# A change to a kernel

A Trainium2 kernel in raw Bass. Each change is traced through the code before it is run; then its result is given, and at the end why.

## The inputs

From the reference program:

~~~python
D_MODEL = 1024
BATCH = 1
SEQ = 128
DEPTH = 2
DEC_BATCH = 1
DEC_SEQ = 256
PAST_LEN = 128
GRID_W = 64
N_BRANCH = 4
BRANCH_W = D_MODEL // 4
POOL_GROUPS = 4
POOL_GC = BRANCH_W // POOL_GROUPS
POOL_WINDOWS = (2, 4, 8, 16)
DA_HEADS = 4
DA_HD = BRANCH_W // DA_HEADS
DA_D = DA_HD // 2
FT_GROUPS = 4
FT_GC = BRANCH_W // FT_GROUPS
MLA_HEADS = 4
MLA_NOPE = 64
MLA_ROPE = 32
MLA_V = 64
MLA_QK = MLA_NOPE + MLA_ROPE
Q_LORA = 192
KV_LORA = 128
FFN_HIDDEN = 2816
CONV_W = 3
ROPE_BASE = 10000.0
EPS = 1e-6
Q_BLOCK = 128
GATE_COLS = N_BRANCH * D_MODEL
POOL_COLS = BRANCH_W
DA_COLS = 3 * DA_HEADS * DA_HD
FT_COLS = BRANCH_W
MLA_COLS = Q_LORA + KV_LORA + MLA_ROPE
IN_COLS = GATE_COLS + POOL_COLS + DA_COLS + FT_COLS + MLA_COLS
IN_SPLITS = [GATE_COLS, GATE_COLS + POOL_COLS, GATE_COLS + POOL_COLS + DA_COLS,
             GATE_COLS + POOL_COLS + DA_COLS + FT_COLS]
kernel_name = 'hybrid_diffusion_prefix_trunk_step'
~~~

The reference program's inputs, by name, type and shape:

~~~text
x_prompt: float32 [1, 128, 1024]
x_sample: float32 [1, 256, 1024]
c: float32 [1, 1024]
c_ctx: float32 [1024]
cache_diff_k: float32 [1, 2, 128, 4, 64]
cache_diff_v: float32 [1, 2, 128, 4, 64]
cache_mla_ckv: float32 [1, 2, 128, 128]
cache_mla_krope: float32 [1, 2, 128, 32]
w_ada: float32 [2, 1024, 6144]
b_ada: float32 [2, 6144]
g_norm1: float32 [2, 1024]
g_norm2: float32 [2, 1024]
w_in: float32 [2, 1024, 5728]
pool_w: float32 [2, 4, 64, 64]
pool_scale: float32 [2, 256]
diff_qnorm: float32 [2, 32]
diff_knorm: float32 [2, 32]
diff_lambda: float32 [2, 4, 32]
diff_subln: float32 [2, 64]
mla_qa_norm: float32 [2, 192]
w_uq: float32 [2, 192, 384]
mla_kv_norm: float32 [2, 128]
w_ukv: float32 [2, 128, 512]
mla_qnorm: float32 [2, 96]
mla_knorm: float32 [2, 96]
w_branch: float32 [2, 4, 256, 1024]
w_out: float32 [2, 1024, 1024]
w_up: float32 [2, 1024, 5632]
conv_w: float32 [2, 3, 5632]
conv_b: float32 [2, 5632]
w_down: float32 [2, 2816, 1024]
~~~

## The kernel

This version passes the check below. Parts that the changes do not touch are left out, as marked.

~~~python
import math
from contextlib import ExitStack
import concourse.bass as bass
from concourse import mybir
F32 = mybir.dt.float32
F32R = mybir.dt.float32r
ACT = mybir.ActivationFunctionType
ALU = mybir.AluOpType
AX = mybir.AxisListType.X
P = 128
D = 1024
KD = D // P
DEPTH = 2
CTX, LAT, PAST = 128, 256, 128
L0 = CTX
TOK = CTX + LAT
GRID_W = 64
HEADS = 4
HD = 64
DAD = 32
QKW = 96
NOPE, ROPE, VW = 64, 32, 64
QL, KVL = 192, 128
FFN = 2816
FB = FFN // P
# ... lines 26 to 29 left out
U_MIX, U_GATE, U_BR, U_OUT, U_UP, U_DN = 13, 32, 8, 8, 2 * FB, 3 * KD
G0 = U_MIX
# ... lines 32 to 54 left out
ADA_TAIL = (0, 0)
MOD_STEP = {17: 3}
# ... lines 57 to 62 stand in the diff
SPLIT_ORDER = (0, 1, 4, 5, 2, 3, 6, 7)
SQUARES = 5
# ... lines 65 to 72 left out
for _name, _w in (("g1", 8), ("g2", 8), ("b_ada", ADA), ("conv_w", 3 * 2 * FB), ("conv_b", 2 * FB),
# ... lines 74 to 76 left out
                  ("w_ukv", HEADS * (NOPE + VW)), ("pool_w", 2 * P)):
# ... lines 78 to 80 left out
SQUARED = ("q0", "q1", "k0", "k1", "cq", "ckv", "cqr")
CCOL = {n: (i * P, (i + 1) * P) for i, n in enumerate(("ones", "ident", "ones32", "ones64"))}
CCOL["dft"] = (4 * P, 6 * P)
CCOL["cos"] = (6 * P, 8 * P)
CCOL["sin"] = (8 * P, 10 * P)
CW = 10 * P
ROTATE = [j ^ 8 for j in range(32)]
TP_C, TP_L = 0, 4 * CTX
TF_C = TP_L + 4 * 2 * LAT
TF_L = TF_C + 2 * CTX
TW = TF_L + 2 * 2 * LAT
HC = 2 * PAST + HEADS * HD + PAST + PAST
# ... lines 93 to 96 left out
def half(h):
    return slice(h % 2 * NOPE, h % 2 * NOPE + NOPE)
class Links:
    def __init__(self, eng, sem):
        self.eng, self.sem, self.n = eng, sem, 0
    def __call__(self, ins):
        self.n += 1
        return ins.then_inc(self.sem, 1)
    def wait(self, but=0):
        self.eng.wait_ge(self.sem, self.n - but)
def program(nc, stream, start_w, ada_w, start_ada, params, caches, consts, time_consts, x_in, cond,
            y_out, k_out, v_out, ckv_out, krope_out):
    ctx = ExitStack()
    with ctx:
        def tile(name, width, offset, dt=F32, parts=P):
            offset = -(-offset // 32) * 32
            return nc.alloc_sbuf_tensor_at(name, [parts, width], dt, offset=offset), offset + 4 * width
        def sem(name):
            return ctx.enter_context(nc.semaphore(name))
# ... lines 116 to 134 left out
        cn, o = tile("consts", CW, o)
        ca, o = tile("cached", HC, o)
        wide_t, o = tile("wide", KD * TOK, o)
        mod_t, o = tile("mod", ADA * 2, o)
        sc1_t, o = tile("scale1", 2 * KD, o)
        sc2_t, o = tile("scale2", 2 * KD, o)
        cond_t, o = tile("cond", 2 * KD, o)
        conds_t, o = tile("cond_silu", STRIP * KD, o)
        lamp_t, o = tile("lam_prod", 2 * DAD, o)
        sm, o = tile("small", 24, o)
        top = o
        gate_a, o = tile("gates_a", PREP_GATES * TOK, top)
        tail = o
        tc, o = tile("time_consts", TW, tail)
        rs_at = -(-o // 32) * 32
        rs_t, o = tile("rstd", 4 * (TOK + PAST), o)
        z_t, o = tile("pool_z", 3 * 2 * P, o)
# ... lines 152 to 158 left out
        val_t, o = tile("val", 3 * HEADS * HD, o)
        vm_t, o = tile("mla_val", 4 * HEADS * VW, o)
        att = o
        pj_t, o = tile("proj", len(PJ) * TOK, att)
        qm_t, o = tile("mla_q", HEADS * TOK, o)
        km_t, o = tile("mla_k", HEADS * TOK, o)
        kmp_t, o = tile("mla_k_past", HEADS * PAST, o)
        pt_t, o = tile("probs_t", 384, o)
        rt_t, rt_end = tile("rope_tmp", 2 * LAT, nc.sbuf_usable_end - 4 * 2 * LAT - 32)
        assert o <= rt_end - 4 * 2 * LAT and rt_end <= nc.sbuf_usable_end, (o, nc.sbuf_usable_end)
        brh_t, o = tile("branch_hi", 6 * TOK, att, F32R)
        brl_t, _ = tile("branch_lo", 8 * TOK, first_at, F32R)
# ... lines 171 to 183 left out
        o, free = top, []
        for end in (rs_at, val_at):
# ... lines 186 to 201 left out
        x, ahi, alo, wide = blocks(x_t), blocks(ahi_t), blocks(alo_t), blocks(wide_t)
        mhi, mlo, br, pj = blocks(mhi_t), blocks(mlo_t), blocks(br_t), blocks(pj_t)
        brl, brh = blocks(brl_t), blocks(brh_t)
        ghi, glo = blocks(ghi_t), blocks(glo_t)
        qm, km, kmp = blocks(qm_t), blocks(km_t), blocks(kmp_t, PAST)
        val, vm = blocks(val_t, HEADS * HD), blocks(vm_t, HEADS * VW)
        conds = blocks(conds_t, STRIP)
        condx = lamp_t[:, 0:2 * KD].rearrange("p (k c) -> p k c", c=2)
        heada = blocks(heada_t, UNIT)
        mod, sc1, sc2 = blocks(mod_t, 2), blocks(sc1_t, 2), blocks(sc2_t, 2)
        gated = [wide[:, 0:4, :], wide[:, 4:8, :], late[:, 0:4, :], late[:, 4:8, :]]
        msum = blocks(ms_t)
        branch_hi = [brh[:, SPLIT_ORDER.index(b)] if b < 6 else ahi[:, b] for b in range(8)]
# ... lines 215 to 218 left out
        rs = blocks(rs_t, TOK + PAST)
# ... lines 220 to 223 left out
        zz, fa = blocks(z_t, 2 * P), blocks(fa_t, 4 * P)
# ... lines 225 to 230 left out
        def pc(name, a=0, b=None, p0=0, p1=P):
            lo, hi = PCOL[name]
            return par[p0:p1, lo + a:(hi if b is None else lo + b)]
# ... lines 234 to 239 stand in the diff
        raw_loaded = [sem(f"raw_loaded{s}") for s in range(SLOTS)]
        ada_loaded = [sem(f"ada_loaded{s}") for s in range(2)]
        norm_ada_loaded = [sem(f"norm_ada_loaded{n}") for n in range(2)]
        hole_ada_loaded = [sem(f"hole_ada_loaded{n}") for n in range(2)]
        shift_ready, gate2_ready = sem("shift_ready"), sem("gate2_ready")
        start_ada_loaded = [sem(f"start_ada_loaded{n}") for n in range(START_ADA)]
        start_w_loaded = [sem(f"start_w_loaded{j}") for j in range(KD)]
        start_w_hi, start_w_lo, start_shift = sem("start_w_hi"), sem("start_w_lo"), sem("start_shift")
        start_read = sem("start_read")
        start_sq_act, start_sq_dve, start_sq_sum = sem("start_sq_act"), sem("start_sq_dve"), sem("start_sq_sum")
        x_loaded = [sem(f"x_loaded{h}") for h in range(2)]
        cond_loaded, ones_loaded, consts_loaded, head_par_loaded, par_loaded = (
            sem(n) for n in ("cond_loaded", "ones_loaded", "consts_loaded", "head_par_loaded",
                           "par_loaded"))
        tc_loaded, stored, y_stored = sem("tc_loaded"), sem("stored"), sem("y_stored")
        hi_ready, lo_ready, unit_done, ada_done = sem("hi_ready"), sem("lo_ready"), sem("unit_done"), sem("ada_done")
        act_own, dve_own, pool_own = sem("act_own"), sem("dve_own"), sem("pool_own")
        cond_exp, cond_ready, eps_ready = sem("cond_exp"), sem("cond_ready"), sem("eps_ready")
        sq_ready, sq_summed, ss_done, rstd_ready, norm_full, norm_hi, norm_lo = (
            sem(n) for n in ("sq_ready", "sq_summed", "ss_done", "rstd_ready", "norm_full", "norm_hi", "norm_lo"))
        mod_read = sem("mod_read")
        mix_out, gate_ready = sem("mix_out"), sem("gate_ready")
        lam_prod, lam_exp = sem("lam_prod_ready"), sem("lam_exp")
        psq, pss, prs = sem("prep_sq"), sem("prep_ss"), sem("prep_rstd")
# ... lines 264 to 269 stand in the diff
        tm1_done, tm1_out, tm2_done, tm2_out = sem("tm1_done"), sem("tm1_out"), sem("tm2_done"), sem("tm2_out")
        scores_done, nm_ready, exp_done, probs_ready, turned, turned_out, av_done, av_out = (
            sem(n) for n in ("scores_done", "negmax_ready", "exp_done", "probs_ready", "turned", "turned_out",
                             "av_done", "av_out"))
        subsq, subss, subrs, sub_out = sem("sub_sq"), sem("sub_ss"), sem("sub_rstd"), sem("sub_out")
        br_hi, br_lo = sem("branch_hi"), sem("branch_lo")
        br_done, gated_ready, merged_ready, mrg_hi, mrg_lo = (
            sem(n) for n in ("branch_done", "gated_ready", "merged_ready", "merged_hi", "merged_lo"))
        x1_ready, x2_ready = sem("x1_ready"), sem("x2_ready")
        tap1, conv_g, conv_v, mlp_tanh, mlp_full, mlp_hi, mlp_lo = (
            sem(n) for n in ("tap1", "conv_gate", "conv_val", "mlp_tanh", "mlp_full", "mlp_hi", "mlp_lo"))
        FROM = 1
        block = ctx.enter_context(nc.Block())
        @block.sync
        def _(sp):
# ... lines 285 to 299 left out
            for h in range(2):
                c0, c1 = h * KD // 2 * TOK, (h + 1) * KD // 2 * TOK
# ... lines 302 to 429 left out
        def _(act):
            def A(out, in_, func, **kw):
                return nc.scalar.activation(out, in_, func, **kw)
# ... lines 433 to 446 left out
            for l in range(DEPTH):
                def split(u, i=0):
                    n = l * UNITS + i * SLOTS + u - SKIP
                    s = n % SLOTS
                    act.wait_ge(raw_loaded[s], 16 * (n // SLOTS + 1))
                    if n >= SLOTS:
                        act.wait_ge(unit_done, FROM + SKIP + n - SLOTS + 1)
                    A(whi[s][:, :], raw[s][:, :], ACT.Copy).then_inc(hi_ready, 1)
                def rstds(items, after={}):
                    for i in range(len(items) + 1):
                        if i < len(items):
                            out, ss, width, ready, (semaphore, count) = items[i]
                            act.wait_ge(semaphore, count)
                            own(A(out, ss, ACT.Ln, scale=1.0 / width, bias=EPSC[0:out.shape[0]]))
                        if i >= 1:
                            out, ready = items[i - 1][0], items[i - 1][3]
                            own.wait(1 if i < len(items) else 0)
                            A(out, out, ACT.Exp, scale=-0.5).then_inc(ready, 1)
                        if i in after:
                            after[i]()
                def norm(n):
# ... lines 468 to 471 left out
                    A(rsn, rsn, ACT.Exp, scale=-0.5).then_inc(rstd_ready, 1)
                    if n == 0 and l > 0:
                        act.wait_ge(shift_ready, l)
                    for k in range(KD):
# ... lines 476 to 479 left out
                        for a, e, c in RANGES:
                            ins = A(ahi[:, k, a:e], wide[:, k, a:e], ACT.Identity, bias=shift[:, k, c:c + 1])
                        ins.then_inc(norm_hi, 1)
                def start_high(j):
                    act.wait_ge(start_w_loaded[j], 16)
                    A(start_hi[j][:, :], start_raw[j][:, :], ACT.Copy).then_inc(start_w_hi, 1)
                norm(0)
# ... lines 487 to 499 stand in the diff
                        rows = QKW if name == "cqr" else P
                        b = u if u < (3 if l else SKIP) else u % 2
                        A(pj[0:rows, PJ[name], :], bank[b][0:rows, 0:TOK], ACT.Copy).then_inc(mix_out, 1)
                    elif name == "v0":
                        A(val[:, 0:2, :], bank[u % 2][:, :].rearrange("p (t c) -> p t c", t=2), ACT.Copy).then_inc(mix_out, 1)
                    else:
                        A(val[:, 2, :], bank[u % 2][:, 0:2 * P], ACT.Copy).then_inc(mix_out, 1)
                    if name in SQUARED:
# ... lines 508 to 515 stand in the diff
                    if g < PREP_GATES:
                        A(gates[g], bank[u % 2][:, 0:TOK], ACT.Copy).then_inc(gate_ready, 1)
                    else:
# ... lines 519 to 526 stand in the diff
                        gate(1)
                        split(G0 + 4)
                    act.wait_ge(uq_done, l * HEADS + h + 1)
# ... lines 530 to 575 stand in the diff
                    act.wait_ge(av_done, FROM + l * STEPS // 2 + i // 2)
                    n = P if (i // 4) % 3 == 0 else 3 * P
                    A(pts[i % 2][:, 0:n], bank[4][:, 0:n], ACT.Copy).then_inc(turned_out, 1)
                def split_branch(n):
                    b = SPLIT_ORDER[n]
                    A(branch_hi[b], br[:, b, :], ACT.Copy).then_inc(br_hi, 1)
                for i in range(STEPS):
# ... lines 583 to 588 left out
                    for m in range(maps):
                        ins = A(exps[:, i % 2, m, 0:n], bank[score_bank(i, m)][:, 0:n], ACT.Exp,
                                scale=DAD ** -0.5 if i < 12 else QKW ** -0.5,
# ... lines 592 to 594 left out
                    if 2 <= i < 6:
                        if i == 2:
                            act.wait_ge(tm2_out, (l + 1) * 4)
# ... lines 598 to 642 left out
                for i in range(FB // 2):
                    for j in range(2):
# ... lines 645 to 650 left out
                        for m in range(2):
                            col = i * 4 + 2 * j + m
                            A(f[:, m, :], bank[2 * j + m][:, 0:TOK], ACT.Identity,
                              scale=pc("conv_w", 2 * FB + col, 2 * FB + col + 1),
# ... lines 655 to 676 left out
        def _(dve):
# ... lines 678 to 701 left out
            for l in range(DEPTH):
                def split(u, i=0):
                    n = l * UNITS + i * SLOTS + u - SKIP
                    s = n % SLOTS
                    dve.wait_ge(hi_ready, n + 1)
                    V.tensor_tensor(wlo[s][:, :], raw[s][:, :], whi[s][:, :].bitcast(F32), ALU.subtract).then_inc(lo_ready, 1)
                def low(out, full, high):
                    return V.tensor_tensor(out, full, high.bitcast(F32), ALU.subtract)
                def modulation(at, q):
                    b, c0 = mod_bank(at, q)
# ... lines 712 to 729 left out
                def norm(n):
                    scale, shift = (sc1, mod[:, 0:8, :]) if n == 0 else (sc2, mod[:, 24:32, :])
# ... lines 732 to 751 left out
                def start_norm(j):
                    c0 = j * 2 * STRIP
# ... lines 754 to 789 left out
                def lambdas():
# ... lines 791 to 795 left out
                    V.reduce_sum(small[:, 4:6], lp, AX).then_inc(lam_prod, 1)
# ... lines 797 to 799 left out
                    own(V.tensor_tensor(NEGLAM, NEGLAM, pc("lam_init"), ALU.subtract))
                    own(V.tensor_tensor(GSUB, pc("subln"), pc("one_minus_init"), ALU.mult))
                for u in range(1 if l else SKIP + 1, U_MIX):
                    split(u + 2)
                    if u == U_MIX - 4:
# ... lines 805 to 813 stand in the diff
                            own.wait()
                        for i, (n0, n1) in enumerate((("q0", "q1"), ("k0", "k1"))):
                            dve.wait_ge(da_normed, l * 4 + 2 * i + 2)
                            dve.wait_ge(da_roped, FROM + l * 2 + i)
                            xs = pj[:, PJ[n0]:PJ[n1] + 1, L0:TOK]
                            tmp = rt_t[:, :].rearrange("p (b t) -> p b t", b=2)
                            own(V.stream_shuffle(tmp, xs, ROTATE))
                            own.wait()
                            own(V.tensor_tensor(tmp, tmp, cc("sin").unsqueeze(1).to_broadcast([P, 2, LAT]), ALU.mult))
# ... lines 823 to 832 stand in the diff
                r = pj[0:NOPE, PJ["cqr"], :]
                V.scalar_tensor_tensor(r, r, pc("qa_b", p1=NOPE), rs_t[0:NOPE, 4 * TOK:5 * TOK], ALU.mult, ALU.mult
                                       ).then_inc(ckv_normed, 1)
                split(G0 + 2)
                split(G0 + 3)
                split(G0 + 4)
                dve.wait_ge(mix_out, (l + 1) * U_MIX)
                src = pj[NOPE:QKW, PJ["cqr"], :].unsqueeze(1).to_broadcast([ROPE, HEADS, TOK])
# ... lines 841 to 858 stand in the diff
                    if i < 2:
                        dve.wait_ge(uq_normed, (l + 1) * HEADS)
                    else:
                        dve.wait_ge(uk_normed, (l + 1) * 5)
                    xs = t[NOPE:QKW, h:h + 2, L0:TOK]
                    dve.wait_ge(mla_roped, FROM + l * 4 + i)
                    tmp = rt_t[NOPE:QKW, :].rearrange("p (b t) -> p b t", b=2)
                    own(V.stream_shuffle(tmp, xs, ROTATE))
                    own.wait()
                    own(V.tensor_tensor(tmp, tmp, cc("sin", NOPE, QKW).unsqueeze(1).to_broadcast([ROPE, 2, LAT]), ALU.mult))
# ... lines 869 to 888 stand in the diff
                    V.tensor_copy(br[:, n:n + 2, c0:c0 + P],
                                  bank[5][:, 0:2 * P].rearrange("p (b t) -> p b t", b=2)).then_inc(av_out, 1)
                def low_branch(n):
                    b = SPLIT_ORDER[n]
                    dve.wait_ge(br_hi, l * 8 + n + 1)
                    low(brl[:, b, :], br[:, b, :], branch_hi[b]).then_inc(br_lo, 1)
                def maxima(i):
# ... lines 896 to 902 left out
                    V.tensor_scalar(small[:, c + 2:c + 2 + maps], small[:, c:c + maps],
                                    -(DAD if i < 12 else QKW) ** -0.5, None, ALU.mult).then_inc(nm_ready, 1)
                for i in range(STEPS):
# ... lines 906 to 923 left out
                    if maps == 2:
# ... lines 925 to 927 left out
                        V.scalar_tensor_tensor(a0, exps[:, i % 2, 1, 0:n], ri[:, 1:2], a0, ALU.mult, ALU.add).then_inc(probs_ready, 1)
                    else:
                        V.tensor_scalar(a0, a0, ri[:, 0:1], None, ALU.mult).then_inc(probs_ready, 1)
                    if i == 18:
                        dve.wait_ge(av_out, FROM + l * 6 + 3)
                        for b in range(2):
# ... lines 934 to 939 stand in the diff
                    split(G0 + PREP_GATES + i + 2)
                split(B0 + 2)
                def merged_low(d):
                    dve.wait_ge(mrg_hi, l * KD + d + 1)
                    V.scalar_tensor_tensor(mlo[:, d, :], msum[:, d % 4, :], 0.5, mhi[:, d, :].bitcast(F32),
                                           ALU.mult, ALU.subtract).then_inc(mrg_lo, 1)
                for d, n in BRANCH:
# ... lines 947 to 956 left out
                    V.scalar_tensor_tensor(gated[d % GATED][:, n, :], gates[n * KD + d], 1.0,
                                           bank[branch_bank[4 * d + n]][:, 0:TOK],
                                           ALU.add, ALU.mult).then_inc(gated_ready, 1)
# ... lines 960 to 1029 left out
        def _(pe):
            T = nc.tensor
            def modulate(w, c):
                at, q, k = ADA_ORDER[c]
                b, c0 = mod_bank(at, q)
# ... lines 1035 to 1060 left out
            for l in range(DEPTH):
# ... lines 1062 to 1075 left out
                def group(u, banks, hi, lo, wait, lag=0):
                    half = KD // 2
                    outs = [bank[b][:, 0:TOK] for b in banks]
# ... lines 1079 to 1144 left out
                def values(u):
                    unit_ready(u)
                    unit_ready(u + 1)
                    half = KD // 2
                    for t, c0 in enumerate(TILES):
                        if t != 1:
                            pe.wait_ge(mix_out, l * U_MIX + u - 1 + t // 2 if l or t else 1)
                        out = bank[(u + t // 2) % 2][:, (t % 2) * 2 * P:(t % 2) * 2 * P + 2 * P]
                        for k in range(KD):
# ... lines 1154 to 1157 left out
                            ins = T.matmul(out, lw, wh[:, k % half, :], start=False, stop=k == KD - 1)
                            if t == 2 and k in (half - 1, KD - 1):
                                ins.then_inc(unit_done, 1)
                for u in range(3 if l else SKIP, U_MIX):
                    if MIX[u] == "v0":
                        values(u)
# ... lines 1164 to 1172 stand in the diff
                    if l == 0 and MIX[u] != "v1" and u + (MIX[u] == "v0") in MIX_ADA:
                        c = HEAD + 2 * MIX_ADA.index(u + (MIX[u] == "v0"))
                        ring_ada(c, c + 2)
                def gate(g):
                    u = G0 + g
                    unit_ready(u)
                    if g < 2:
                        pe.wait_ge(mix_out, (l + 1) * U_MIX - 1 + g)
                    else:
                        pe.wait_ge(gate_ready, l * U_GATE + g - 1)
                    dense(bank[u % 2][:, 0:TOK], u, range(KD), HI, LO).then_inc(unit_done, 1)
                gate(0)
                pe.wait_ge(mod_read, FROM + 6 * l + 3)
                pe.wait_ge(psq, l * 7 + 7)
                T.matmul(bank[7][:, 0:TOK], cc("ones"), wide[:, 5, :], start=True, stop=True).then_inc(pss, 1)
# ... lines 1188 to 1194 stand in the diff
                             start=True, stop=False)
# ... lines 1196 to 1243 stand in the diff
                        ins = T.matmul(bank[2 + t // 2][:, c:c + P], pj[:, PJ["xa0"] + b, c0:c0 + P],
# ... lines 1245 to 1263 stand in the diff
                                 tc[:, TF_C + q * CTX:TF_C + (q + 1) * CTX], start=q == 0, stop=q == 1)
                    for t in range(2):
                        for q in range(2):
                            c = TF_L + (q * 2 + t) * LAT
# ... lines 1268 to 1275 stand in the diff
                    if i >= 1:
                        pe.wait_ge(exp_done, l * STEPS + i)
                    rows = [slice(r * DAD, (r + 1) * DAD) for r in range(4)]
                    qs = [pj[r, PJ["q0"] + b, q0:q0 + P] for r in rows]
# ... lines 1280 to 1305 left out
                def weigh(i):
# ... lines 1307 to 1311 left out
                    for k, t in enumerate(blocks_of):
                        for h in (h0, h0 + 1):
# ... lines 1314 to 1319 left out
                            else:
                                v = ca[:, 256 + h * HD:256 + (h + 1) * HD]
                            ins = T.matmul(out, v, pt[h % 2][:, k, :], start=k == 0, stop=k == len(blocks_of) - 1)
# ... lines 1323 to 1333 stand in the diff
                        pe.wait_ge(subsq, l + 1)
                        for b in range(2):
                            T.matmul(bank[(6, 3)[b]][:, 0:TOK], cc("ones64"), wide[:, b, :], start=True, stop=True).then_inc(subss, 1)
                    gate(PREP_GATES + i)
# ... lines 1338 to 1404 left out
def _constants():
    import numpy as np
    f = np.float32
    cn = np.zeros((P, CW), f)
    def put(name, a):
        cn[:a.shape[0], CCOL[name][0]:CCOL[name][0] + a.shape[1]] = a
    put("ident", np.eye(P))
    put("ones", np.ones((P, P)))
    put("ones32", np.kron(np.eye(4), np.ones((32, 32))))
    put("ones64", np.kron(np.eye(2), np.ones((64, 64))))
    j = np.arange(HD)
    ang = 2 * np.pi * np.outer(j, j) / HD
    put("dft", np.concatenate([np.kron(np.eye(2), np.cos(ang)), np.kron(np.eye(2), np.sin(ang))], 1))
    half = 8
    inv = (np.float32(10000.0) ** (-np.arange(half, dtype=f) / f(half))).astype(f)
    t = np.arange(LAT)
    for name, fn in (("cos", np.cos), ("sin", np.sin)):
# ... lines 1422 to 1424 left out
        put(name, np.tile(np.concatenate([s * rows, rows, s * cols, cols]), (4, 1)))
# ... lines 1426 to 1442 left out
def kernel(**inputs):
# ... lines 1444 to 1455 left out
    for l in range(DEPTH):
# ... lines 1457 to 1480 left out
        def put(name, a):
            a = np.asarray(a)
            par[l, :a.shape[0], PCOL[name][0]:PCOL[name][0] + a.shape[1]] = a
# ... lines 1484 to 1489 left out
        put("qn", np.tile(w["diff_qnorm"][l], 4)[:, None])
        put("kn", np.tile(w["diff_knorm"][l], 4)[:, None])
        put("subln", np.tile(w["diff_subln"][l], 2)[:, None])
# ... lines 1493 to 1519 left out
    cn, tc = _constants()
# ... lines 1521 to 1523 left out
    outs = {"y_out": (P, KD * TOK), "k_out": (DEPTH, P, 2 * CTX), "v_out": (DEPTH, CTX, 256),
# ... lines 1525 to 1529 left out
    got = run_bass_kernel_spmd(nc, [arrays], core_ids=[0]).results[0]
# ... lines 1531 to 1535 left out
    ckv = np.asarray(got["ckv_out"]).transpose(0, 2, 1).reshape(1, DEPTH, CTX, KVL)
    kr = np.asarray(got["krope_out"]).transpose(0, 2, 1).reshape(1, DEPTH, CTX, ROPE)
    return tuple(np.ascontiguousarray(a) for a in (y_prompt, y_sample, k, v, ckv, kr))
~~~

## The check

Each version is built for the chip and then run in the instruction-level simulator with its race detector on. The run must end, and the outputs must be finite and agree with the reference within bounds. A version can fail by a data race, a semaphore race, a deadlock, NaN or inf, wrong values, a read of memory that it has not written, or a refusal by the build. The simulator fills memory that was never written with NaN and refuses most reads of bytes that still belong to an earlier tile.

## Change 1, to the kernel above

~~~diff
--- before.py
+++ after.py
@@ -57,6 +57,8 @@
 STRIP = 32
 PREP_GATES = 8
 SCORE_BANK = (2, 3, 6, 7)
+UQ_BANK, UK_BANK = (3, 2, 6, 7), (2, 6, 7, 4)
+FOURIER_BANK, POOL_BANK = (5, 2, 6), (3, 7)
 STEPS = 24
 MIX = ["xa0", "xa1", "q0", "q1", "k0", "k1", "xc0", "xc1", "v0", "v1", "cq", "ckv", "cqr"]
 PJ = {n: i for i, n in enumerate(("xa0", "xa1", "xc0", "xc1", "q0", "q1", "k0", "k1", "cq", "ckv", "cqr"))}
@@ -234,6 +236,14 @@
         def cc(name, p0=0, p1=P, a=0, b=None):
             lo, hi = CCOL[name]
             return cn[p0:p1, lo + a:(hi if b is None else lo + b)]
+        def strip(g):
+            return slice(32 * g, 32 * g + 32)
+        def head_sums():
+            return cc("ones32").rearrange("p (h c) -> p c h", h=4)[:, 0:8, :]
+        def head_spread(g):
+            return cn[strip(g), CCOL["ident"][0] + 32 * g:CCOL["ident"][0] + 32 * g + 4].unsqueeze(2).to_broadcast([32, 4, 32])
+        def row_spread(g):
+            return cn[strip(g), CCOL["ident"][0] + 32 * g:CCOL["ident"][0] + 32 * g + 1].to_broadcast([32, QKW])
         bank = [ctx.enter_context(nc.psum_tensor(f"bank{i}", [P, 512], F32)) for i in range(8)]
         RANGES = ((0, CTX, 0), (L0, TOK, 1))
         TILES = (0, L0, L0 + P)
@@ -264,6 +274,7 @@
         da_normed, ckv_normed, da_roped = sem("da_normed"), sem("ckv_normed"), sem("da_roped")
         uq_done, uq_out, uqsq, uqss, uqrs, uq_normed = (
             sem(n) for n in ("uq_done", "uq_out", "uq_sq", "uq_ss", "uq_rstd", "uq_normed"))
+        da_spread, uq_spread, uk_spread = sem("da_spread"), sem("uq_spread"), sem("uk_spread")
         uk_done, uk_out, kr_copied, uksq, ukss, ukrs, uk_normed = (
             sem(n) for n in ("uk_done", "uk_out", "kr_copied", "uk_sq", "uk_ss", "uk_rstd", "uk_normed"))
         vm_done, vm_out, mla_roped = sem("vm_done"), sem("vm_out"), sem("mla_roped")
@@ -487,13 +498,14 @@
                 if l == 0:
                     for u in range(SKIP, SKIP + 3):
                         split(u)
-                outs = [rs_t[:, i * TOK:(i + 1) * TOK] for i in range(5)] + [z_t[:, 0:TOK]]
                 for u in range(U_MIX):
                     if u >= (1 if l else SKIP + 1):
                         split(u + 2)
                     if u == U_MIX - 4:
                         act.wait_ge(lam_prod, l + 1)
                         A(small[:, 6:8], small[:, 4:6], ACT.Exp).then_inc(lam_exp, 1)
+                    if u == U_MIX - 3:
+                        rstds([(rs_t[:, 0:TOK], bank[2][:, 0:TOK], DAD, prs, (pss, l * 3 + 1))])
                     act.wait_ge(unit_done, FROM + l * UNITS + u + 1)
                     name = MIX[u]
                     if name in PJ:
@@ -508,8 +520,6 @@
                         i, rows = SQUARED.index(name), NOPE if name == "cqr" else P
                         act.wait_ge(mix_out, l * U_MIX + u + 1)
                         A(wide[0:rows, i, :], pj[0:rows, PJ[name], :], ACT.Square).then_inc(psq, 1)
-                    if u == U_MIX - 3:
-                        rstds([(outs[i], bank[2 + i][:, 0:TOK], DAD, prs, (pss, l * 6 + i + 1)) for i in range(4)])
                 def gate(g):
                     u = G0 + g
                     act.wait_ge(unit_done, FROM + l * UNITS + u + 1)
@@ -519,8 +529,8 @@
                         A(gates[g], bank[u % 2][:, 0:TOK], ACT.Tanh, scale=0.5).then_inc(gate_ready, 1)
                 split(G0 + 2)
                 gate(0)
-                rstds([(outs[i], bank[2 + i][:, 0:TOK], (QL, KVL)[i - 4], prs, (pss, l * 6 + 10 - i))
-                       for i in (5, 4)])
+                rstds([(z_t[:, 0:TOK], bank[7][:, 0:TOK], KVL, prs, (pss, l * 3 + 2)),
+                       (rs_t[:, 4 * TOK:5 * TOK], bank[6][:, 0:TOK], QL, prs, (pss, l * 3 + 3))])
                 split(G0 + 3)
                 for h in range(HEADS):
                     if h == 0:
@@ -530,46 +540,42 @@
                     A(qm[0:QKW, h, :], bank[4 + h][0:QKW, 0:TOK], ACT.Copy).then_inc(uq_out, 1)
                 act.wait_ge(uq_out, (l + 1) * HEADS)
                 A(wide[0:QKW, 0:4, :], qm[0:QKW, :, :], ACT.Square).then_inc(uqsq, 1)
+                act.wait_ge(tm1_done, l * 5 + 1)
+                A(zz[:, 0:2, :], bank[2][:, :].rearrange("p (t c) -> p t c", t=2), ACT.Copy).then_inc(tm1_out, 1)
+                act.wait_ge(tm1_done, l * 5 + 2)
+                A(zz[:, 2, :], bank[3][:, 0:2 * P], ACT.Copy).then_inc(tm1_out, 1)
                 gate(2)
                 split(G0 + 5)
-                rstds([(rs[0:QKW, h, 0:TOK], bank[4 + h][0:QKW, 0:TOK], QKW, uqrs, (uqss, l * HEADS + h + 1))
-                       for h in range(HEADS)])
+                rstds([(rs_t[:, TOK:2 * TOK], bank[4][:, 0:TOK], QKW, uqrs, (uqss, l + 1))])
+                act.wait_ge(vm_done, l * 2 + 1)
+                A(vm[:, 0:2, :], bank[3][:, :].rearrange("p (t c) -> p t c", t=2), ACT.Copy).then_inc(vm_out, 1)
+                act.wait_ge(uk_out, l * 5 + 1)
+                act.wait_ge(kr_copied, (l + 1) * 2)
+                A(wide_t[0:QKW, 4 * TOK:4 * TOK + 512], kmp_t[0:QKW, :], ACT.Square).then_inc(uksq, 1)
                 gate(3)
                 split(G0 + 6)
-                act.wait_ge(vm_done, l * 2 + 1)
-                A(vm[:, 0:2, :], bank[3][:, :].rearrange("p (t c) -> p t c", t=2), ACT.Copy).then_inc(vm_out, 1)
                 act.wait_ge(uk_out, (l + 1) * 5)
-                act.wait_ge(kr_copied, (l + 1) * 2)
                 A(wide[0:QKW, 0:4, :], km[0:QKW, :, :], ACT.Square).then_inc(uksq, 1)
-                A(wide_t[0:QKW, 4 * TOK:4 * TOK + 512], kmp_t[0:QKW, :], ACT.Square).then_inc(uksq, 1)
                 gate(4)
                 split(G0 + 7)
-                act.wait_ge(uq_normed, (l + 1) * HEADS)
-                rstds([(rs_t[0:QKW, h * TOK:(h + 1) * TOK], bank[4 + h][0:QKW, 0:TOK], QKW, ukrs, (ukss, l * 5 + h + 1))
-                       for h in range(HEADS)]
-                      + [(rs_t[0:QKW, 4 * TOK:4 * TOK + 512], bank[2][0:QKW, :], QKW, ukrs, (ukss, l * 5 + 5))])
+                rstds([(rs_t[:, 2 * TOK:3 * TOK], bank[4][:, 0:TOK], QKW, ukrs, (ukss, l * 2 + 1)),
+                       (rs_t[0:QKW, 4 * TOK:4 * TOK + 512], bank[5][0:QKW, :], QKW, ukrs, (ukss, l * 2 + 2))])
                 act.wait_ge(vm_done, l * 2 + 2)
                 A(vm[:, 2:4, :], bank[3][:, :].rearrange("p (t c) -> p t c", t=2), ACT.Copy).then_inc(vm_out, 1)
                 gate(5)
                 split(G0 + 8)
-                act.wait_ge(prs, (l + 1) * 6)
-                act.wait_ge(ckv_normed, l + 1)
-                for t in range(3):
-                    act.wait_ge(tm1_done, l * 5 + 1 + t)
-                    A(fa[:, t, :], bank[4 + t][:, :], ACT.Copy).then_inc(tm1_out, 1)
-                act.wait_ge(tm1_done, l * 5 + 4)
-                A(zz[:, 0:2, :], bank[2][:, :].rearrange("p (t c) -> p t c", t=2), ACT.Copy).then_inc(tm1_out, 1)
-                act.wait_ge(tm1_done, l * 5 + 5)
-                A(zz[:, 2, :], bank[3][:, 0:2 * P], ACT.Copy).then_inc(tm1_out, 1)
                 gate(6)
                 split(G0 + 9)
+                for t in range(3):
+                    act.wait_ge(tm1_done, l * 5 + 3 + t)
+                    A(fa[:, t, :], bank[FOURIER_BANK[t]][:, :], ACT.Copy).then_inc(tm1_out, 1)
                 for b in range(2):
                     act.wait_ge(tm2_done, l * 4 + b + 1)
-                    A(br[:, b, :], bank[2 + b][:, 0:TOK], ACT.Copy, scale=pc("pool_scale", b, b + 1)).then_inc(tm2_out, 1)
+                    A(br[:, b, :], bank[POOL_BANK[b]][:, 0:TOK], ACT.Copy, scale=pc("pool_scale", b, b + 1)).then_inc(tm2_out, 1)
+                gate(7)
                 for b in range(2):
                     act.wait_ge(tm2_done, l * 4 + b + 3)
                     A(br[:, 4 + b, :], bank[4 + b][:, 0:TOK], ACT.Copy).then_inc(tm2_out, 1)
-                gate(7)
                 tanhs()
                 def turn_out(i):
                     act.wait_ge(turned, l * STEPS + i + 1)
@@ -805,9 +811,9 @@
                         lambdas()
                     if u == U_MIX - 2:
                         for i, (name, gain) in enumerate((("q0", "qn"), ("q1", "qn"), ("k0", "kn"), ("k1", "kn"))):
-                            dve.wait_ge(prs, l * 6 + i + 1)
+                            dve.wait_ge(da_spread, l * 4 + i + 1)
                             r = pj[:, PJ[name], :]
-                            V.scalar_tensor_tensor(r, r, pc(gain), rs_t[:, i * TOK:(i + 1) * TOK], ALU.mult, ALU.mult).then_inc(da_normed, 1)
+                            V.scalar_tensor_tensor(r, r, pc(gain), bank[2 + i][:, 0:TOK], ALU.mult, ALU.mult).then_inc(da_normed, 1)
                     if u == U_MIX - 1:
                         if l == 0:
                             modulation(0, 2)
@@ -823,10 +829,10 @@
                             own(V.tensor_tensor(xs, xs, cc("cos").unsqueeze(1).to_broadcast([P, 2, LAT]), ALU.mult))
                             own.wait()
                             V.tensor_tensor(xs, xs, tmp, ALU.add).then_inc(da_roped, 1)
-                dve.wait_ge(prs, l * 6 + 5)
+                dve.wait_ge(prs, l * 3 + 2)
                 r = pj[:, PJ["ckv"], :]
                 own(V.scalar_tensor_tensor(r, r, pc("kvn"), z_t[:, 0:TOK], ALU.mult, ALU.mult))
-                dve.wait_ge(prs, l * 6 + 6)
+                dve.wait_ge(prs, l * 3 + 3)
                 r = pj[:, PJ["cq"], :]
                 own(V.scalar_tensor_tensor(r, r, pc("qa_a"), rs_t[:, 4 * TOK:5 * TOK], ALU.mult, ALU.mult))
                 own.wait()
@@ -841,18 +847,18 @@
                 V.tensor_copy(km[NOPE:QKW, :, :], src).then_inc(kr_copied, 1)
                 src = ca[NOPE:QKW, HC - PAST:HC].unsqueeze(1).to_broadcast([ROPE, HEADS, PAST])
                 V.tensor_copy(kmp[NOPE:QKW, :, :], src).then_inc(kr_copied, 1)
-                for h in range(HEADS):
-                    dve.wait_ge(uqrs, l * HEADS + h + 1)
-                    V.scalar_tensor_tensor(qm[0:QKW, h, :], qm[0:QKW, h, :], pc("mqn", p1=QKW), rs[0:QKW, h, 0:TOK],
-                                           ALU.mult, ALU.mult).then_inc(uq_normed, 1)
-                split(G0 + 5)
                 dve.wait_ge(uk_done, l * 5 + 1)
                 for h in range(2):
                     ins = V.tensor_copy(kmp[0:NOPE, h:HEADS:2, :], bank[2][half(h), 0:2 * PAST].rearrange("p (h t) -> p h t", h=2))
                 ins.then_inc(uk_out, 1)
+                split(G0 + 5)
                 for h in range(HEADS):
                     dve.wait_ge(uk_done, l * 5 + h + 2)
                     V.tensor_copy(km[0:NOPE, h, :], bank[4 + h // 2][half(h), 0:TOK]).then_inc(uk_out, 1)
+                for h in range(HEADS):
+                    dve.wait_ge(uq_spread, l * HEADS + h + 1)
+                    V.scalar_tensor_tensor(qm[0:QKW, h, :], qm[0:QKW, h, :], pc("mqn", p1=QKW), bank[UQ_BANK[h]][0:QKW, 0:TOK],
+                                           ALU.mult, ALU.mult).then_inc(uq_normed, 1)
                 split(G0 + 6)
                 def rope(i):
                     t, h = (qm, km)[i // 2], 2 * (i % 2)
@@ -869,20 +875,18 @@
                     own(V.tensor_tensor(xs, xs, cc("cos", NOPE, QKW).unsqueeze(1).to_broadcast([ROPE, 2, LAT]), ALU.mult))
                     own.wait()
                     V.tensor_tensor(xs, xs, tmp, ALU.add).then_inc(mla_roped, 1)
-                rope(0)
+                split(G0 + 7)
                 for h in range(HEADS):
-                    dve.wait_ge(ukrs, l * 5 + h + 1)
-                    V.scalar_tensor_tensor(km[0:QKW, h, :], km[0:QKW, h, :], pc("mkn", p1=QKW),
-                                           rs_t[0:QKW, h * TOK:(h + 1) * TOK], ALU.mult, ALU.mult).then_inc(uk_normed, 1)
-                dve.wait_ge(ukrs, l * 5 + 5)
+                    dve.wait_ge(uk_spread, l * HEADS + h + 1)
+                    V.scalar_tensor_tensor(km[0:QKW, h, :], km[0:QKW, h, :], pc("mkn", p1=QKW), bank[UK_BANK[h]][0:QKW, 0:TOK],
+                                           ALU.mult, ALU.mult).then_inc(uk_normed, 1)
+                dve.wait_ge(ukrs, (l + 1) * 2)
                 V.scalar_tensor_tensor(kmp_t[0:QKW, :], kmp_t[0:QKW, :], pc("mkn", p1=QKW),
                                        rs_t[0:QKW, 4 * TOK:4 * TOK + 512], ALU.mult, ALU.mult).then_inc(uk_normed, 1)
-                split(G0 + 7)
+                rope(0)
                 split(G0 + 8)
                 rope(1)
-                rope(2)
                 split(G0 + 9)
-                rope(3)
                 def attention_out(i):
                     n, c0 = (2 if i < 12 else 6), TILES[(i // 4) % 3]
                     dve.wait_ge(av_done, FROM + (l * STEPS + i + 1) // 2)
@@ -934,6 +938,8 @@
                             dve.wait_ge(subrs, l * 2 + b + 1)
                             r = br[:, 2 + b, :]
                             V.scalar_tensor_tensor(r, r, GSUB, wide[:, 2 + b, :], ALU.mult, ALU.mult).then_inc(sub_out, 1)
+                    if i in (12, 14):
+                        rope(i // 2 - 4)
                     if i in MOD_STEP:
                         dve.wait_ge(mla_roped, FROM + (l + 1) * 4)
                         modulation(l, MOD_STEP[i])
@@ -1164,9 +1170,15 @@
                     elif MIX[u] in PJ:
                         if u == U_MIX - 3:
                             pe.wait_ge(consts_loaded, 16)
+                            pe.wait_ge(psq, l * 7 + 4)
                             for i in range(4):
-                                pe.wait_ge(psq, l * 7 + i + 1)
-                                T.matmul(bank[2 + i][:, 0:TOK], cc("ones32"), wide[:, i, :], start=True, stop=True).then_inc(pss, 1)
+                                ins = T.matmul(bank[2][strip(i), 0:TOK], head_sums(), wide[:, i, :], start=True, stop=True)
+                            ins.then_inc(pss, 1)
+                        if u == U_MIX - 2:
+                            pe.wait_ge(prs, l * 3 + 1)
+                            for i in range(4):
+                                T.matmul(bank[2 + i][:, 0:TOK], head_spread(i), rs_t[strip(i), 0:TOK],
+                                         start=True, stop=True).then_inc(da_spread, 1)
                         unit_ready(u)
                         pe.wait_ge(mix_out, l * U_MIX + u - 1 if l or u > SKIP else 2)
                         dense(bank[u % 2][:, 0:TOK], u, range(KD), HI, LO).then_inc(unit_done, 1)
@@ -1188,7 +1200,7 @@
                 T.matmul(bank[6][:, 0:TOK], cc("ones"), wide[:, 4, :], start=True, stop=False)
                 T.matmul(bank[6][:, 0:TOK], cc("ones", 0, NOPE), wide[0:NOPE, 6, :], start=False, stop=True).then_inc(pss, 1)
                 gate(1)
-                pe.wait_ge(prs, (l + 1) * 6)
+                pe.wait_ge(prs, (l + 1) * 3)
                 pe.wait_ge(ckv_normed, l + 1)
                 for h in range(HEADS):
                     T.matmul(bank[4 + h][0:QKW, 0:TOK], pc("w_uq_a", h * QKW, (h + 1) * QKW), pj[:, PJ["cq"], :],
@@ -1196,48 +1208,6 @@
                 for h in range(HEADS):
                     T.matmul(bank[4 + h][0:QKW, 0:TOK], pc("w_uq_b", h * QKW, (h + 1) * QKW, 0, NOPE), pj[0:NOPE, PJ["cqr"], :],
                              start=False, stop=True).then_inc(uq_done, 1)
-                gate(2)
-                pe.wait_ge(uqsq, l + 1)
-                for h in range(HEADS):
-                    T.matmul(bank[4 + h][0:QKW, 0:TOK], cc("ones", 0, QKW, 0, QKW), wide[0:QKW, h, :],
-                             start=True, stop=True).then_inc(uqss, 1)
-                gate(3)
-                wk = pc("w_ukv").rearrange("p (h c) -> p h c", h=HEADS)
-                pe.wait_ge(da_roped, FROM + (l + 1) * 2)
-                for h in range(HEADS):
-                    ins = T.matmul(bank[2][half(h), h // 2 * PAST:(h // 2 + 1) * PAST], wk[:, h, 0:NOPE], ca[:, 512:512 + PAST],
-                                   start=True, stop=True)
-                ins.then_inc(uk_done, 1)
-                pe.wait_ge(uqrs, (l + 1) * HEADS)
-                for h in range(HEADS):
-                    T.matmul(bank[4 + h // 2][half(h), 0:TOK], wk[:, h, 0:NOPE], pj[:, PJ["ckv"], :],
-                             start=True, stop=True).then_inc(uk_done, 1)
-                def latent_values(t):
-                    src = ca[:, 512:512 + PAST] if t == 3 else pj[:, PJ["ckv"], TILES[t]:TILES[t] + P]
-                    return T.matmul(bank[3][:, (t % 2) * 256:(t % 2) * 256 + 256].rearrange("p (h c) -> p h c", h=HEADS),
-                                    src, wk[:, :, NOPE:], start=True, stop=True)
-                latent_values(0)
-                latent_values(1).then_inc(vm_done, 1)
-                gate(4)
-                pe.wait_ge(uksq, (l + 1) * 2)
-                pe.wait_ge(uk_out, (l + 1) * 5)
-                for h in range(HEADS):
-                    T.matmul(bank[4 + h][0:QKW, 0:TOK], cc("ones", 0, QKW, 0, QKW), wide[0:QKW, h, :],
-                             start=True, stop=True).then_inc(ukss, 1)
-                T.matmul(bank[2][0:QKW, :], cc("ones", 0, QKW, 0, QKW), wide_t[0:QKW, 4 * TOK:4 * TOK + 512],
-                         start=True, stop=True).then_inc(ukss, 1)
-                pe.wait_ge(vm_out, l * 2 + 1)
-                latent_values(2)
-                latent_values(3).then_inc(vm_done, 1)
-                gate(5)
-                for t, c0 in enumerate(TILES):
-                    pe.wait_ge(ukrs, l * 5 + t + 1)
-                    for b in range(2):
-                        ins = T.matmul(bank[4 + t][:, b * 2 * P:(b + 1) * 2 * P], pj[:, PJ["xc0"] + b, c0:c0 + P], cc("dft"),
-                                       start=True, stop=True)
-                    ins.then_inc(tm1_done, 1)
-                pe.wait_ge(vm_out, (l + 1) * 2)
-                pe.wait_ge(ukrs, (l + 1) * 5)
                 for t, c0 in enumerate(TILES):
                     for b in range(2):
                         c = (t % 2) * 2 * P + b * P
@@ -1245,19 +1215,77 @@
                                        pc("pool_w", b * P, (b + 1) * P), start=True, stop=True)
                     if t >= 1:
                         ins.then_inc(tm1_done, 1)
+                gate(2)
+                wk = pc("w_ukv").rearrange("p (h c) -> p h c", h=HEADS)
+                def latent_values(t):
+                    src = ca[:, 512:512 + PAST] if t == 3 else pj[:, PJ["ckv"], TILES[t]:TILES[t] + P]
+                    return T.matmul(bank[3][:, (t % 2) * 256:(t % 2) * 256 + 256].rearrange("p (h c) -> p h c", h=HEADS),
+                                    src, wk[:, :, NOPE:], start=True, stop=True)
+                pe.wait_ge(uqsq, l + 1)
+                for h in range(HEADS):
+                    ins = T.matmul(bank[4][strip(h), 0:TOK], cc("ones", 0, QKW, 0, 32), wide[0:QKW, h, :], start=True, stop=True)
+                ins.then_inc(uqss, 1)
+                pe.wait_ge(tm1_out, l * 5 + 2)
+                for h in range(HEADS):
+                    ins = T.matmul(bank[2][half(h), h // 2 * PAST:(h // 2 + 1) * PAST], wk[:, h, 0:NOPE], ca[:, 512:512 + PAST],
+                                   start=True, stop=True)
+                ins.then_inc(uk_done, 1)
+                latent_values(0)
+                latent_values(1).then_inc(vm_done, 1)
+                gate(3)
+                pe.wait_ge(uqrs, l + 1)
+                for h in range(HEADS):
+                    T.matmul(bank[4 + h // 2][half(h), 0:TOK], wk[:, h, 0:NOPE], pj[:, PJ["ckv"], :],
+                             start=True, stop=True).then_inc(uk_done, 1)
+                pe.wait_ge(vm_out, l * 2 + 1)
+                pe.wait_ge(uk_out, l * 5 + 1)
+                for h in range(HEADS):
+                    T.matmul(bank[UQ_BANK[h]][0:QKW, 0:TOK], row_spread(h), rs_t[strip(h), TOK:2 * TOK],
+                             start=True, stop=True).then_inc(uq_spread, 1)
+                gate(4)
+                pe.wait_ge(uksq, (l + 1) * 2)
+                pe.wait_ge(uk_out, (l + 1) * 5)
+                for h in range(HEADS):
+                    ins = T.matmul(bank[4][strip(h), 0:TOK], cc("ones", 0, QKW, 0, 32), wide[0:QKW, h, :], start=True, stop=True)
+                ins.then_inc(ukss, 1)
+                T.matmul(bank[5][0:QKW, :], cc("ones", 0, QKW, 0, QKW), wide_t[0:QKW, 4 * TOK:4 * TOK + 512],
+                         start=True, stop=True).then_inc(ukss, 1)
+                pe.wait_ge(uq_normed, l * HEADS + 1)
+                latent_values(2)
+                latent_values(3).then_inc(vm_done, 1)
+                gate(5)
+                pe.wait_ge(ukrs, l * 2 + 1)
+                pe.wait_ge(uq_normed, (l + 1) * HEADS)
+                for h in range(HEADS):
+                    T.matmul(bank[UK_BANK[h]][0:QKW, 0:TOK], row_spread(h), rs_t[strip(h), 2 * TOK:3 * TOK],
+                             start=True, stop=True).then_inc(uk_spread, 1)
                 gate(6)
-                pe.wait_ge(tm1_out, (l + 1) * 5)
+                pe.wait_ge(ukrs, (l + 1) * 2)
+                for t, c0 in enumerate(TILES):
+                    if t >= 1:
+                        pe.wait_ge(uk_normed, l * 5 + t)
+                    for b in range(2):
+                        ins = T.matmul(bank[FOURIER_BANK[t]][:, b * 2 * P:(b + 1) * 2 * P], pj[:, PJ["xc0"] + b, c0:c0 + P], cc("dft"),
+                                       start=True, stop=True)
+                    ins.then_inc(tm1_done, 1)
                 pe.wait_ge(tc_loaded, (l + 1) * 16)
                 for b in range(2):
+                    if b == 0:
+                        pe.wait_ge(vm_out, (l + 1) * 2)
+                    else:
+                        pe.wait_ge(uk_normed, l * 5 + 3)
                     for g in (2 * b, 2 * b + 1):
                         r = HD * (g % 2)
-                        T.matmul(bank[2 + b][r:r + HD, 0:CTX], zz[:, 0, g * HD:(g + 1) * HD],
+                        T.matmul(bank[POOL_BANK[b]][r:r + HD, 0:CTX], zz[:, 0, g * HD:(g + 1) * HD],
                                  tc[:, TP_C + g * CTX:TP_C + (g + 1) * CTX], start=True, stop=True)
                         for t in range(2):
                             c = TP_L + (g * 2 + t) * LAT
-                            ins = T.matmul(bank[2 + b][r:r + HD, L0:TOK], zz[:, 1 + t, g * HD:(g + 1) * HD],
+                            ins = T.matmul(bank[POOL_BANK[b]][r:r + HD, L0:TOK], zz[:, 1 + t, g * HD:(g + 1) * HD],
                                            tc[:, c:c + LAT], start=t == 0, stop=t == 1)
                     ins.then_inc(tm2_done, 1)
+                gate(7)
+                pe.wait_ge(tm1_out, (l + 1) * 5)
+                pe.wait_ge(uk_normed, l * 5 + 4)
                 for b in range(2):
                     for q in range(2):
                         T.matmul(bank[4 + b][:, 0:CTX], fa[:, 0, (2 * b + q) * P:(2 * b + q + 1) * P],
@@ -1268,8 +1296,8 @@
                             ins = T.matmul(bank[4 + b][:, L0:TOK], fa[:, 1 + t, (2 * b + q) * P:(2 * b + q + 1) * P],
                                            tc[:, c:c + LAT], start=t == 0 and q == 0, stop=t == 1 and q == 1)
                     ins.then_inc(tm2_done, 1)
-                gate(7)
-                pe.wait_ge(tm2_out, (l + 1) * 4)
+                pe.wait_ge(tm2_out, l * 4 + 2)
+                pe.wait_ge(da_roped, FROM + (l + 1) * 2)
                 def pair_scores(i):
                     qt, b = (i // 4) % 3, i % 4 // 2
                     q0 = TILES[qt]
@@ -1323,11 +1351,15 @@
                     ins.then_inc(av_done, 1)
                 for i in range(STEPS):
                     if i == 12:
+                        pe.wait_ge(uk_normed, (l + 1) * 5)
+                    if i == 16:
                         pe.wait_ge(mla_roped, FROM + (l + 1) * 4)
                     if i >= 12:
                         scores(i)
                     elif i % 2 == 0:
                         pair_scores(i)
+                    if i == 2:
+                        pe.wait_ge(tm2_out, (l + 1) * 4)
                     if i >= 2:
                         turn(i - 2)
                     if i == 16:
~~~

### Trace

1. Hunks in order.
   - Constants: `UQ_BANK`, `UK_BANK`, `FOURIER_BANK`, `POOL_BANK`.
   - Helpers: `strip`, `head_sums`, `head_spread`, `row_spread` over `cn`.
   - Semaphores: `da_spread`, `uq_spread`, `uk_spread`.
   - ACT: one packed rstd for q/k; `prs` and `pss` 3 per layer; `zz` copies early; `uqrs` 1 and `ukrs` 2 per layer; `kmp` squared first; `fa` after gate 6.
   - DVE: gains multiply by PSUM banks 2..5, `UQ_BANK`, `UK_BANK`; splits moved; `rope(2)`, `rope(3)` moved to steps 12 and 14.
   - PE: strip sums, spreads, pool stage early, Fourier after gate 6, `tm2_out` and `mla_roped` waits moved, `uk_normed` waits added.

2. Packed sum arithmetic. `head_sums()` has shape [128, 8, 4], and element (c,h) is `ones32[p, 32h+c]`, so output row 4c+h holds the sum of head h. The write to `bank[2][strip(i), 0:TOK]` fills 32 rows, and four strips fill 128, so ACT's read of `bank[2][:, 0:TOK]` meets no unwritten row. `head_spread(g)` takes identity rows 32g..32g+31, columns 32g..32g+3, each repeated 32 times; output row 32h+c picks rstd row 32g+h, which is head h. Correct.

3. Row spread. `row_spread(g)` is column 0 of the strip's identity repeated 96 times, so all 96 outputs get rstd row 32g. The sum behind it is `cc("ones", 0, QKW, 0, 32)` times `wide[0:QKW, h, :]`, 96 rows into 32 equal rows. The other 31 rows are written and finite, so 0 times them is 0.

4. Are the tile positions legal? Inputs start at partitions 0/32/64/96 with K=32, and outputs at the same starts with M=32. The Trainium skill (TensorE page) allows starts at 0/32/64/96. Its PSUM page makes `first_mm` act per bank and quadrant, so four strips in one bank do not clear each other. Different row tiles of one tiling mode must not write one bank and quadrant at once: spreads go to banks 2,3,4,5, then 3,2,6,7, then 2,6,7,4, always distinct within a group. Each DVE multiply has one SBUF tensor and one PSUM tensor, inside the one-PSUM-input rule.

5. q/k chain, l=0. ACT squares q0..k1 and `psq` reaches 4. PE at u=10 waits `psq` 4 and raises `pss` to 1. ACT at u=10 runs `rstds` before its unit 10 wait, giving `prs` 1. PE at u=11 waits it and writes banks 2..5, raising `da_spread` 1..4. DVE at u=11 waits those after split(13), whose high part ACT issues at its own u=11. That ACT point does not need DVE's gains, and PE's unit 11 was split at u=9. No cycle. Bank 2 is rewritten only after Ln read it, since `prs` follows the Exp, which waits on the Ln.

6. Norms. PE raises `pss` to 2 on bank 7 and 3 on bank 6. ACT pairs bank 7 with `l*3+2` and bank 6 with `l*3+3`; DVE uses the same `prs` counts, z first. For l=1 these are 4, 5, 6. Consistent.

7. Removed ACT waits on `prs` and `ckv_normed` guarded z_t, which holds the ckv rstd and then becomes `zz`. The `zz` copy waits `tm1_done`; PE issued that after `wait_ge(prs, (l+1)*3)` and `wait_ge(ckv_normed, l+1)`. DVE's read of z_t was covered by `own.wait()` before `ckv_normed`. Closed transitively. Banks 2 and 3, taken by the pool stage, were last read by `da_normed` 1 and 2, which DVE itself awaited in the rope before `ckv_normed`. Closed.

8. Bank life, middle section.
   - Bank 4 strips: after `uqsq`, which ACT issued after `uq_out` 4.
   - Banks 2 and 3 for past keys and values: `tm1_out` 2.
   - Banks 4/5 for new keys: `uqrs`; bank 5's copy is covered by `uqsq`.
   - `uq_spread`, banks 3,2: `vm_out` 1, `uk_out` 1; 6 and 7 copied out earlier.
   - `ukss`, banks 4 and 5: `uk_out` 5.
   - Values 2 and 3 in bank 3: `uq_normed` 1, exactly the h=0 reader.
   - `uk_spread`, banks 2,6,7,4: all `uq_normed`, and `ukrs` 1 frees bank 4.
   - Fourier 5,2,6: `ukrs` 2, `uk_normed` 1, `uk_normed` 2.
   - Pool output 3,7: `vm_out` 2, `uk_normed` 3.
   - Fourier output 4,5: `uk_normed` 4 and `tm1_out` 5.
   Every reader has its wait.

9. SBUF life. ACT's square of `kmp` waits `uk_out` 1 and `kr_copied` 2, covering both partition ranges. Its square of `km` follows `uk_out` 5; the `wide` blocks were read by sums ACT has already awaited through `uqss`. `qm` and `km` are scaled after spreads that follow the squares. rs_t columns end at 4*384+512 = 2048, its width.

10. Deadlock in the middle. DVE split(G0+5) needs ACT's after gate 2, and PE gate 2 precedes `uk_done`. PE gate 5 needs DVE split(G0+5), placed before the `km` copies. PE gate 6 needs split(G0+6), after `uq_normed`, whose spreads PE issued before gate 4. PE gate 7 needs split(G0+7), placed before the k gains. ACT's `fa` copies follow gate 6 and PE issues their matmuls after gate 6; PE awaits `tm1_out` 5 only after issuing gate 7, and ACT reaches `fa` without gate 7. No cycle.

11. Attention start. Score banks 2,3,6,7: 2 and 6 are freed by `tm1_out` 5, 3 and 7 by `tm2_out` `l*4+2`. Bank 4 (turning) and bank 5 (weighing) come after `if i == 2` waits all of `tm2_out`. Later gates may lie over rs_t: ACT gate 8 needs PE's unit G0+8, whose low part DVE issues after its last rs_t read. The `da_roped` wait now stands before `pair_scores`, its first consumer.

12. Late ropes. Steps 12..15 have tile `(i//4)%3` = 0, and `n = P` there implies 128 context keys, columns 0:128. `rope(2)` and `rope(3)` write only `L0:TOK`, from 128 up. Does PE's wait at 16 close a loop? Rope 3 stands at DVE step 14, before split(G0+24), which PE step 16 needs for its gate in any case. Whether an earlier instruction of DVE step 14 needs PE step 16 depends on lines 906 to 923, left out. Nothing printed shows such a wait. Counts: rope 2 waits `FROM+l*4+2`, met by ropes 0 and 1, and step 17 waits for four.

13. No fault found. The riskiest accesses are the delayed `km` ropes beside context scores, closed by `L0:TOK` against columns 0:128, with `mla_roped` at step 16; and the bank reuse, closed by the per-head `uq_normed`/`uk_normed` waits. Residual risk lies in left-out step scheduling, hidden aliases and the builder's handling of 3-D stationary operands. The forecast is a pass.

Verdict before the run: it passes the check (chance of passing: 82 in 100).

### Result

The version was refused by the build.

~~~text
AssertionError: matmul: the stationary operand (lhsT) lowers to [[1280, 128], [1, 8], [32, 4]], which must be a [K, M] pattern with exactly one free dimension (got 3 dims including the partition dim); slice or rearrange lhsT so its free dims merge (the compiler back end: "RHS AP can only have one free dimension")
  line 1561, in kernel: program(nc, **args)
  line 1035, in program: @block.tensor
  line 1175, in _: ins = T.matmul(bank[2][strip(i), 0:TOK], head_sums(), wide[:, i, :], start=True, stop=True)
~~~

## Trying a fix

The message refuses the stationary operand of the first strip sum. `head_sums()` splits `ones32` into `h` and `c` and reverses them, giving [1, 8] and [32, 4] after the partition pair [1280, 128]. A stride-1 run of 8 inside jumps of 32 cannot merge into the single free dimension required. The line change 1 added in `head_sums` sets it off. `head_spread` has the same slip: four identity columns, each repeated 32 times, lower to [1, 4], [0, 32]. A repair needs one-step operands in both places and the same head mapping. Every fourth column of `ones32` gives row m the sum of head m // 8, so head h holds rows 8h to 8h+7. The spread then becomes one broadcast column per head and output quadrant, without a new constant or SBUF space.

~~~diff
--- before.py
+++ after.py
@@ -240,7 +240,8 @@
             return slice(32 * g, 32 * g + 32)
         def head_sums():
-            return cc("ones32").rearrange("p (h c) -> p c h", h=4)[:, 0:8, :]
-        def head_spread(g):
-            return cn[strip(g), CCOL["ident"][0] + 32 * g:CCOL["ident"][0] + 32 * g + 4].unsqueeze(2).to_broadcast([32, 4, 32])
+            return cc("ones32")[:, 0:P:4]
+        def head_spread(g, h):
+            c = CCOL["ident"][0] + 32 * g + 8 * h
+            return cn[strip(g), c:c + 1].to_broadcast([32, 32])
         def row_spread(g):
             return cn[strip(g), CCOL["ident"][0] + 32 * g:CCOL["ident"][0] + 32 * g + 1].to_broadcast([32, QKW])
@@ -1178,6 +1179,8 @@
                             pe.wait_ge(prs, l * 3 + 1)
                             for i in range(4):
-                                T.matmul(bank[2 + i][:, 0:TOK], head_spread(i), rs_t[strip(i), 0:TOK],
-                                         start=True, stop=True).then_inc(da_spread, 1)
+                                for h in range(4):
+                                    ins = T.matmul(bank[2 + i][strip(h), 0:TOK], head_spread(i, h), rs_t[strip(i), 0:TOK],
+                                                   start=True, stop=True)
+                                ins.then_inc(da_spread, 1)
                         unit_ready(u)
                         pe.wait_ge(mix_out, l * U_MIX + u - 1 if l or u > SKIP else 2)
~~~

`head_sums` lowers to one step of 4 with count 32, and each `head_spread` to a step of 0 with count 32. Identity column 32g+8h selects a row holding head h, and four quadrants fill all 128 rows that DVE reads. Each bank still gets one row tile, and `da_spread` still rises four times per layer. The new risk is the builder's view of a zero-step stationary operand, which `row_spread` also uses; left-out bank users could hide a second fault. Chance of passing: 72 in 100.

The patched version passed the check.

The run confirms that the build accepts the step-4 and broadcast operands and that the outputs agree; no chip ran it. The patch cures the fault for the check and keeps the packed rstd, giving up 4 spread matmuls per layer for 16. The `head_spread` mend was not tested alone. "A stride-1 run of 8 inside jumps of 32" is false: [1, 8] is the outer dimension and [32, 4] the inner.

## Why change 1 failed

The rule that decides the case comes from the build's message: a stationary operand is a [K, M] pattern with exactly one free dimension. Two free dimensions such as these, [1, 8] and [32, 4], merge only where the outer step equals the inner step times the inner count, here 32 * 4 = 128, while the outer step is 1.

Before the change the stationary operand of these sums was `cc("ones32")`, a plain slice of 128 columns, which kept the rule. `row_spread` keeps it too, with one free dimension, and it stands unchanged in the patched version.

On a chip. The build refuses this version, so no program exists and nothing reaches a chip.

The trace in hindsight. Step 2 wrote down the decisive fact, "`head_sums()` has shape [128, 8, 4]", then checked which value each element holds and which rows are filled, and ended "Correct". Step 4, headed as a legality check, covered start partitions, row tiles and the PSUM input rule but not the number of free dimensions of the stationary operand. It also ran two kinds of matmul together: the strip sums have K=128 or 96 with M=32 outputs at partitions 0/32/64/96, whereas the spreads of that version have K=32 inputs at those starts and M=128 or 96 outputs at partition 0. Step 13 named "3-D stationary operands" as leftover risk without testing them.

The printed code gave a contrast. The stationary `wk[:, h, 0:NOPE]` fixes the head and has one free dimension, whereas `wk[:, :, NOPE:]`, with two, is used only as the moving operand. `.unsqueeze(2).to_broadcast([32, 4, 32])` deserved the same test. Step 2's value arithmetic was right for the intended matrices; what failed was the form of the operand. The patched version changes that form, and with it which rows of the strip hold each head's sum: rows 4c+h before, rows 8h to 8h+7 after.

To carry over. When a change builds a matmul's stationary operand with a rearrange, a broadcast or a slice of a view with several free dimensions, write out its [step, count] pairs and see whether the free dimensions merge into one. A correct element mapping does not make the pattern legal.
